# A change to a kernel

A Trainium2 kernel in Tile. Each change is traced through the code before it is run; then its result is given, and at the end why.

## The inputs

From the reference program:

~~~python
D_MODEL = 1024
BATCH = 1
SEQ = 1024
DEPTH = 1
MEM_LEN = 256
NORM_EPS = 1e-6
HALF_STEP = 0.5
D_FF = 2816
RWKV_HEADS = 8
RWKV_HEAD_DIM = 64
RWKV_WIDTH = RWKV_HEADS * RWKV_HEAD_DIM
DECAY_LORA = 64
AAA_LORA = 64
GATE_LORA = 128
RWKV_GN_EPS = 64e-5
RWKV_SIZES = (RWKV_WIDTH, RWKV_WIDTH, RWKV_WIDTH, DECAY_LORA, AAA_LORA, GATE_LORA)
RWKV_COLS = 3 * RWKV_WIDTH + DECAY_LORA + AAA_LORA + GATE_LORA
SWA_Q_HEADS = 8
SWA_KV_HEADS = 2
SWA_GROUP = SWA_Q_HEADS // SWA_KV_HEADS
SWA_HEAD_DIM = 64
SWA_SIZES = (SWA_Q_HEADS * SWA_HEAD_DIM, SWA_KV_HEADS * SWA_HEAD_DIM, SWA_KV_HEADS * SWA_HEAD_DIM)
SWA_COLS = SWA_Q_HEADS * SWA_HEAD_DIM + 2 * SWA_KV_HEADS * SWA_HEAD_DIM
WINDOW = 128
BLOCK = 128
ROPE_THETA = 500000.0
ROPE_DIM = SWA_HEAD_DIM // 4
MEM_HEADS = 4
MEM_HEAD_DIM = 128
MEM_WIDTH = MEM_HEADS * MEM_HEAD_DIM
N_BRANCH = 3
BRANCH_WIDTH = 512
IN_SIZES = (RWKV_COLS, SWA_COLS, MEM_WIDTH, N_BRANCH * D_MODEL)
NEG_INF = -1e30
~~~

The reference program's inputs, by name, type and shape:

~~~text
x: float32 [1, 1024, 1024]
mem: float32 [1, 256, 1024]
positions: int32 [1, 1024]
ffn1_pre_g: float32 [1, 1024]
ffn1_w_in: float32 [1, 1024, 5632]
ffn1_w_out: float32 [1, 2816, 1024]
ffn1_post_g: float32 [1, 1024]
mix_pre_g: float32 [1, 1024]
w_in: float32 [1, 1024, 6144]
gate_b: float32 [1, 3072]
rwkv_mu: float32 [1, 1792]
rwkv_w0: float32 [1, 512]
rwkv_w_up: float32 [1, 64, 512]
rwkv_a0: float32 [1, 512]
rwkv_a_up: float32 [1, 64, 512]
rwkv_g_up: float32 [1, 128, 512]
rwkv_k_k: float32 [1, 512]
rwkv_k_a: float32 [1, 512]
rwkv_r_k: float32 [1, 8, 64]
rwkv_gn_g: float32 [1, 512]
rwkv_gn_b: float32 [1, 512]
swa_sinks: float32 [1, 8]
mem_norm_g: float32 [1, 1024]
mem_w_kv: float32 [1, 1024, 1024]
w_branch: float32 [1, 3, 512, 1024]
w_out: float32 [1, 1024, 1024]
mix_post_g: float32 [1, 1024]
ffn2_pre_g: float32 [1, 1024]
ffn2_w_in: float32 [1, 1024, 5632]
ffn2_w_out: float32 [1, 2816, 1024]
ffn2_post_g: float32 [1, 1024]
~~~

## The kernel

This version passes the check below. Parts that the changes do not touch are left out, as marked.

~~~python
import contextlib
import numpy as np
import concourse.bacc as bacc
import concourse.bass as bass
import concourse.tile as tile
from concourse import mybir
from concourse.bass_utils import run_bass_kernel_spmd
F32 = mybir.dt.float32
F32R = mybir.dt.float32r
I32 = mybir.dt.int32
ALU = mybir.AluOpType
ACT = mybir.ActivationFunctionType
AXX = mybir.AxisListType.X
P = 128
T = 1024
TH = 512
D = 1024
KD = D // P
DFF = 2816
KF = DFF // P
MEM = 256
EPS = 1e-6
KP = KF // 2
OUT_FORMS = (("b11", 0), ("b21", 1), ("t2", "s2"), ("t3", "s3"), ("t4", 3), ("t1", "s1"), ("b22", "s4"))
B_FORM = {b: i for i, (b, _) in enumerate(OUT_FORMS)}
SUMS = ("s1", "s2", "s3", "s4")
LAST_FORM = len(OUT_FORMS) - 1
FIRST = {"ffn1": 9, "ffn2": 13}
PINS = {"ffn1": (78,), "ffn2": (42, 114), "outs": (12,), "mixer": (27, 132), "projection": (21,)}
MIX_FIRST = (12, 13, 8, 4)
FILL = (18, 19, 14, 15)
HALVES = ((0, 0, TH), (1, 0, TH))
TAIL = ((1, 0, TH // 2), (1, TH // 2, TH))
NPAIR = 4
MAIN_PSUM = ("po", "px", "py", "pr", "pgate", "pq", "pb", "pw")
OPS = 8
KEEP = KP - OPS
RAWS = 5
SCRATCH = 1024
FORM_TILES = {"ffn1": 8, "ffn2": 12}
# ... lines 41 to 49 stand in the diff
C = 64
NC_ = T // C
DECAY = float(np.exp(-0.5))
GN_EPS = 64e-5
THETA = 500000.0
def _two_pi_parts():
    rest, parts = 2.0 * np.pi, []
    for _ in range(2):
        parts.append(float(np.ldexp(np.floor(np.ldexp(rest, 8 + 11 * len(parts))), -8 - 11 * len(parts))))
        rest -= parts[-1]
    return parts + [float(np.float32(rest))]
# ... lines 61 to 81 left out
class WindowBlock(Block):
# ... lines 83 to 91 left out
    def scores(self):
        nc, V, S, k = self.nc, self.nc.vector, self.nc.scalar, self.k
        before = P if self.b else 0
# ... lines 95 to 97 left out
        for kv in (0, 1):
            for q in (0, 1):
                ps = k.psum("sc")
                rows = slice(q * 64, q * 64 + 64)
                for j in (0, 1):
                    last = self.mm(ps[:, j * n : (j + 1) * n], self.qs[rows, kv * 2 + j], self.kd[kv][rows, kcols])
# ... lines 104 to 119 left out
        V, S, tc, sc, st = self.nc.vector, self.nc.scalar, self.k.tc, self.sc, self.st
# ... lines 121 to 130 left out
    def turn(self):
        self.pt = self.pool.tile([P, 2, 8, P], F32, tag="pt", name="pt", bufs=2)
        for i in (0, 4):
            ps = self.k.psum("ptr")
            for j in range(4):
                last = self.turned(ps[:, j * P : (j + 1) * P], self.sc[:, i + j])
# ... lines 137 to 142 left out
    def values(self):
        ps = self.k.psum("pv")
        parts = (self.vt[:, self.b - 1], self.vd[:, self.b - 1]) if self.b else (self.vt[:, 0],)
# ... lines 146 to 152 left out
class MemoryBlock(Block):
# ... lines 154 to 158 left out
    def scores(self):
        V, S = self.nc.vector, self.nc.scalar
        scale = float(128 ** -0.5)
        banks = []
        st = self.pool.tile([P, 3, 4], F32, tag="mst", name="mst", bufs=2)
        for a in (0, 1):
            ps = self.k.psum("msc")
            for j in (0, 1):
                last = self.mm(ps[:, j * MEM : (j + 1) * MEM], self.qm[:, 2 * a + j], self.km[:, 2 * a + j])
# ... lines 168 to 171 left out
        for i in range(4):
            S.activation(self.pr[:, i], banks[i // 2][:, (i % 2) * MEM : (i % 2 + 1) * MEM], ACT.Exp, scale=scale,
                         bias=st[:, 1, i : i + 1], accum_out=st[:, 2, i : i + 1])
# ... lines 175 to 177 left out
        return last
    def turn(self):
        self.pt = self.pool.tile([P, 4, 2, P], F32, tag="pt", name="mpt", bufs=2)
        for a in (0, 1):
            ps = self.k.psum("mptr")
            for j in (0, 1):
                for kt in (0, 1):
                    last = self.turned(ps[:, (j * 2 + kt) * P : (j * 2 + kt + 1) * P], self.pr[:, 2 * a + j, kt * P : (kt + 1) * P])
            self.copied = [self.nc.scalar.copy(self.pt[:, 2 * a : 2 * a + 2], ps.rearrange("p (j k c) -> p j k c", j=2, k=2))]
        return last
    def values(self):
        ps = self.k.psum("mpv")
        for h in range(4):
            for kt in (0, 1):
                self.mm(ps[:, h * P : (h + 1) * P], self.vm[:, kt, h * P : (h + 1) * P], self.pt[:, h, kt, :], start=kt == 0, stop=kt == 1)
        self.k.y_out(ps, self.y_d, self.b, self.pool)
# ... lines 194 to 200 stand in the diff
    def gate_order(n):
        return [(0, 0)] + [i for j in range(1, n) for i in ((j, 0), (j - 1, 1))] + [(n - 1, 1)]
    def plan(self):
        io, seq = self.io, []
        for f in ("ffn1", "ffn2"):
            items = [(f + "_gate", i) for i in self.gate_order(FIRST[f])] + [(f + "_rest", j) for j in range(FIRST[f])]
            items += [(f + "_pair", j) for j in range(FIRST[f], KF)]
            items += [(f + "_out", (n, q)) for n in range(len(OUT_FORMS)) for q in range(KP)]
            if f == "ffn1":
                seq += items
# ... lines 211 to 218 stand in the diff
                seq += items
        self.seq = seq
        self.held = None
        self.raws = []
        for name, i in seq:
            f, _, kind = name.partition("_")
# ... lines 225 to 227 left out
            if kind == "gate":
                self.raws.append(io[f + "_in"][i[0]][:, i[1] * KH : (i[1] + 1) * KH])
                continue
            strips = [(f + "_in", i), (f + "_in", i + KF)] if kind else [(name, i)]
            self.raws += [io[n][j][:, a : a + KH] for n, j in strips for a in (0, KH)]
        self.raw_pos, self.raw_ready = 0, []
        self.lead, self.urgent = 300, 1000
# ... lines 235 to 246 left out
        bufs = KEEP if pool else OPS
        pool = pool or self.wpool
        hi = pool.tile([P, 4, P], F32R, tag="w_hi", name="w_hi", bufs=bufs)
        self.nc.scalar.copy(hi, x)
        lo = pool.tile([P, 4, P], F32R, tag="w_lo", name="w_lo", bufs=bufs)
        self.split_last = self.nc.vector.tensor_tensor(lo, x, hi.bitcast(F32), ALU.subtract)
        return hi, lo
    def operands(self):
        V = self.nc.vector
        odd = False
        for name, i in self.seq:
            kind = name.partition("_")[2]
            odd = not odd and kind == "gate"
            a1 = self.raw(RAWS - 1 - (kind == "gate" and not odd))
            if kind == "out":
                kept = name == "ffn2_out" and i[0] == LAST_FORM and i[1] < KEEP
# ... lines 263 to 267 left out
            a2 = self.raw(RAWS - 2)
# ... lines 269 to 271 left out
            if kind in ("rest", "pair"):
                b1, b2 = self.raw(RAWS - 3), self.raw(RAWS - 4)
# ... lines 274 to 287 left out
        with self.tc.high_priority(offset=self.lead if lead is None else lead):
# ... lines 289 to 294 left out
    def take(self, name, i, hold=False):
        if not hold:
            self.op_base = self.op_use
        self.prefetch()
        key, op = self.ops_ready.pop(0)
        assert key == (name, i), (key, name, i)
        self.op_use += 1
        return op
# ... lines 303 to 308 left out
    def vec(self, name, j=0):
        o, n = VOFF[name]
        return self.vecs[:, o + j : o + j + 1]
# ... lines 312 to 318 left out
        for i, _ in enumerate(self.project_steps(w, u, outs)):
# ... lines 320 to 326 left out
    def product(self, ps, w, x, first=False, last=False):
        for k in range(KH):
            self.mm3(ps, tuple(t[:, k] for t in w), x[k], first and k == 0, last and k == KH - 1, skip_group_check=True)
    def psum(self, name="mm"):
        tag = "mm" if name in MAIN_PSUM else "bg"
        return self.pmm.tile([P, TH], F32, tag=tag, name=name, bufs=4)
    def rstd(self, sqs, width, pool, n, between):
        nc = self.nc
        V = nc.vector
        keep = self.tc.keep_in_program_order
        nb = n // P
        ps = self.psum("ps_ms")
# ... lines 339 to 341 left out
        m, y, hm, q = (pool.tile([P, 4], F32, tag="rs" + t, name="rs" + t, bufs=2)[:, :nb] for t in "myhq")
        with self.tc.high_priority(offset=self.lead):
# ... lines 344 to 353 left out
        with self.tc.high_priority(offset=self.lead):
# ... lines 355 to 357 left out
    def last_root(self, sqs, pool):
        nc = self.nc
        V, S = nc.vector, nc.scalar
        keep = self.tc.keep_in_program_order
        nb = sqs[0].shape[1] // P
        ps, out = self.psum("ps_ms"), self.psum("ps_rs")
# ... lines 364 to 368 left out
        with self.tc.high_priority(offset=self.lead):
# ... lines 370 to 378 left out
    def inverse_root(self, sq, pool, between=None):
        nc = self.nc
        n = sq.shape[1]
        hi, lo, y = (pool.tile([P, n], t, tag=f"sq{n}", name=name, bufs=4) for t, name in ((F32R, "sq_hi"), (F32R, "sq_lo"), (F32, "rs")))
        ps = self.psum("ps_rs")[:, :n]
        V, S = nc.vector, nc.scalar
        keep = self.tc.keep_in_program_order
        with self.tc.high_priority(offset=self.lead):
# ... lines 387 to 392 left out
        with self.tc.high_priority(offset=self.lead):
# ... lines 394 to 406 left out
    def split(self, x, hi, lo):
        self.nc.scalar.copy(hi, x)
        self.nc.vector.tensor_tensor(lo, x, hi.bitcast(F32), ALU.subtract)
    def sum_squares(self, xs, pool):
        nc = self.nc
        n = xs[0].shape[1]
        acc = None
        for x in xs:
            sq = pool.tile([P, n], F32, tag=f"sq{n}", name="sq", bufs=4)
            nc.scalar.activation(sq, x, ACT.Square)
            if acc is None:
                acc = sq
            else:
                nc.vector.tensor_tensor(acc, acc, sq, ALU.add)
        return acc
    def pre_norm(self, x, part, gname, u, pool):
        h, lo, hi = part
        xs = [t[h][:, lo:hi] for t in x]
        rs = self.inverse_root(self.sum_squares(xs, pool), pool)
# ... lines 426 to 434 stand in the diff
        out = self.new_u()
        for h in (0, 1):
            for k in range(KD):
                out[k][h] = self.qpool.tile([P, TH], F32, tag="acc", name="acc", bufs=16)
        return out
    def project_first(self, u, h, raws):
        for raw, f in zip(raws, MIX_FIRST):
            w, o = self.strip("win", f), self.psum("pr")
            yield from self.project_steps(w, u, {h: o})
            self.nc.scalar.copy(raw[:, 8 + h * TH : 8 + (h + 1) * TH], o)
    def factors_norm(self, xs, part, gname, pool, between=None, then=None):
        h, lo, hi = part
        xs = [x[h][:, lo:hi] for x in xs]
        rs = self.inverse_root(self.sum_squares(xs, pool), pool, between)
        for k in range(KD) if then else (0, 4, 1, 5, 2, 6, 3, 7):
            self.nc.vector.scalar_tensor_tensor(xs[k], xs[k], self.vec(gname, k), rs, ALU.mult, ALU.mult)
# ... lines 451 to 453 left out
        self.fs = {"b11": [], "b21": []}
# ... lines 455 to 463 left out
    def factors_begin(self, pool):
        fs = self.fs
        for n in ("t2", "b22", "t1"):
            fs[n] = [(self.u_tile(), self.u_tile()) for _ in range(KH)]
        self.t2, self.t3 = ([pool.tile([P, TH], F32, tag="t", name="t", bufs=8) for _ in range(KH)] for _ in (0, 1))
    def quarters(self, xs):
        return ([xs[k + a][h] for k in range(KH)] for h in (0, 1) for a in (0, KH))
    def factors_part(self, xs, part, pool):
        V = self.nc.vector
        fs, t2, t3 = self.fs, self.t2, self.t3
        x11, x21, x12, x22 = self.quarters(xs)
# ... lines 475 to 479 left out
        for k in range(KH):
            t1 = pool.tile([P, TH], F32, tag="up" if k < 2 else "m1", name="t1", bufs=2)
            V.tensor_tensor(*cut(t1, x12[k], x11[k]), ALU.subtract)
            self.split(*cut(t1, *fs["t1"][k]))
    def factors_end(self, xs):
        V = self.nc.vector
        fs = self.fs
        x11, x21, x12, x22 = self.quarters(xs)
# ... lines 488 to 492 left out
        for x, n in ((self.t3, "t3"), (x22, "b22"), (self.t2, "t4")):
            for k in range(KH):
                self.split(x[k], *fs[n][k])
    def ffn_in(self, f, x, form_d, first_d, parts, norm):
        nc, V = self.nc, self.nc.vector
        with self.tc.tile_pool(reuse_waits="tile", name="ffn_in", bufs=2) as pool:
# ... lines 499 to 501 left out
            for part in parts:
# ... lines 503 to 506 left out
            for _ in gates:
                pass
            self.log_table, self.up = False, None
            pairs = []
# ... lines 511 to 518 stand in the diff
        nc, fs, sums = self.nc, self.fs, {}
        for j, part in self.gate_order(FIRST[f]):
            if not part:
                sums[j] = self.psum("px")
            w, x = self.take(f + "_gate", (j, part)), fs["b21" if part else "b11"]
            for k in range(KH):
                self.mm3(sums[j], tuple(t[:, k] for t in w), x[k], not part and k == 0, part > 0 and k == KH - 1, skip_group_check=True)
                yield 3
            tag, bufs = ("gate", 6) if part else ("px", 3)
            t = pool.tile([P, TH], F32, tag=tag, name="first", bufs=bufs)
            with self.tc.high_priority(offset=self.urgent):
                nc.scalar.copy(t, sums[j])
            nc.sync.dma_start(first_d[j, part], t)
    def pinned(self):
        n = self.pins.pop(0) if self.pins else None
        if n is None:
            return contextlib.nullcontext()
        while self.gone < n:
            self.gone += next(self.ahead)
        return self.tc.issue_after(self.last_mm.ins)
# ... lines 539 to 550 stand in the diff
        nc, V = self.nc, self.nc.vector
        a11, a12, a21, a22 = a
        with self.tc.issue_after(behind.ins):
            V.tensor_tensor(a22, a21, a22, ALU.add)
# ... lines 555 to 562 stand in the diff
            self.sums_loads("ffn2", q, a)
            yield
            self.sums_made("ffn2", q, a, self.split_last)
    def unit(self):
        if self.units:
            next(self.units, None)
    def out_forms(self, i, first, second, pool, form_d):
        nc, V = self.nc, self.nc.vector
        (b11, b12), (b21, b22) = first, second
        t2, t3, t4 = (pool.tile([P, TH], F32, tag="t", name=n, bufs=8) for n in ("h2", "h3", "h4"))
        V.tensor_tensor(t3, b22, b12, ALU.subtract)
        V.tensor_tensor(t2, t3, b11, ALU.add)
        V.tensor_tensor(b12, b12, b11, ALU.subtract)
        V.tensor_tensor(t4, b21, t2, ALU.subtract)
        for n, t in (("b11", b11), ("b21", b21), ("t2", t2), ("t3", t3), ("t4", t4), ("t1", b12), ("b22", b22)):
            nc.sync.dma_start(form_d[B_FORM[n], i], t)
    def ffn_in_gate(self, name, j, pool):
        nc, fs = self.nc, self.fs
        px, py = self.psum("px"), self.psum("py")
        self.product(px, self.take(name, j), fs["b11"], True)
        x = pool.tile([P, TH], F32, tag="px", name="m1", bufs=3)
        with self.tc.high_priority(offset=self.urgent):
            nc.scalar.copy(x, px)
        self.product(py, self.take(name, j), fs["b21"], True, True)
        g = pool.tile([P, TH], F32, tag="gate", name="g", bufs=6)
        with self.tc.high_priority(offset=self.urgent):
# ... lines 589 to 591 left out
    def ffn_in_pair(self, f, j, pool, first_d):
        nc, fs = self.nc, self.fs
        V = nc.vector
        ahead = j < FIRST[f]
        name = f + ("_rest" if ahead else "_pair")
        if ahead:
            px = self.psum("px")
            m1 = pool.tile([P, TH], F32, tag="m1", name="m1", bufs=2)
            g0 = pool.tile([P, TH], F32, tag="gate", name="g", bufs=6)
            nc.sync.dma_start(m1, first_d[j, 0])
            nc.sync.dma_start(g0, first_d[j, 1])
        else:
            px, _, g0 = self.ffn_in_gate(name, j, pool)
        def out(ps, what):
            t = pool.tile([P, TH], F32, tag="px", name=what, bufs=3)
            with self.tc.high_priority(offset=self.lead):
                if ahead:
                    V.tensor_tensor(t, ps, m1, ALU.add)
                else:
                    nc.scalar.copy(t, ps)
            return t
        pz = self.psum("pz")
# ... lines 614 to 618 left out
        up = pool.tile([P, TH], F32, tag="up", name="up", bufs=2)
        with self.tc.high_priority(offset=self.lead):
            self.up = V.tensor_tensor(up, px, z, ALU.add)
        self.product(pz, self.take(name, j), fs["b22"], last=True)
        g1 = pool.tile([P, TH], F32, tag="gate", name="g", bufs=6)
# ... lines 624 to 639 left out
        return self.forms.tile([P, TH], F32R, tag="form", name="form", bufs=self.form_extra)
# ... lines 641 to 654 left out
        kept = {}
# ... lines 656 to 674 left out
        self.ffn_out(f, LAST_FORM, nxt, acc, part=TAIL[0], kept=kept)
# ... lines 676 to 683 left out
        for _ in self.ffn_out_steps(*args, **kw):
            pass
    def ffn_out_steps(self, f, n, hid, acc, first=0, end=KH, part=(0, 0, TH), kept=None):
        _, lo, hi = part
# ... lines 688 to 702 left out
        add = lambda out, x: self.nc.vector.tensor_tensor(out, ps, x, ALU.add)
# ... lines 704 to 724 left out
        h, lo, hi = part
# ... lines 726 to 733 left out
    def post_norm(self, acc, part, gcol, xr, pool, save=None):
        nc = self.nc
        h, lo, hi = part
        cols = slice(h * TH + lo, h * TH + hi)
        xs = [acc[k][h][:, lo:hi] for k in range(KD)]
        end = save is self.io["out"]
        last = end and cols.stop == T
        with self.tc.high_priority(offset=self.urgent if end else 0):
# ... lines 742 to 745 left out
        rs = self.last_root(sqs, pool) if last else self.inverse_root(sq, pool, self.between)
# ... lines 747 to 755 left out
        nc, io = self.nc, self.io
        V = nc.vector
# ... lines 758 to 785 left out
        self.half_gb = cp.tile([P, 24], F32, name="half_gb")
# ... lines 787 to 802 left out
        before = cp.tile([P, P], F32, name="is_before")
        nc.gpsimd.memset(before, 1.0)
        nc.gpsimd.affine_select(before, before, [[1, P]], ALU.is_gt, 0.0, base=0, channel_multiplier=-1)
# ... lines 806 to 818 left out
        cur, before = (self.chunked(raw[:, i : i + T], out) for i in (8, 7))
# ... lines 820 to 826 left out
        bufs = 1 if tag == "rawl" else len(MIX_FIRST) - 1
        return self.rawpool.tile([P, T + 8], F32R, tag=tag, name=name, bufs=bufs)[:, :T]
    def halves_split(self, name, x, lo):
        hi = self.raw_part("raw", name + "_hi")
# ... lines 831 to 847 left out
    def rwkv_prep(self, u, pool, pk_d, ab_d, bonus_d, att_d):
        nc = self.nc
        V, S = nc.vector, nc.scalar
        keep = self.tc.keep_in_program_order
        t4 = lambda n: pool.tile([P, T], F32, tag="t4", name=n)
# ... lines 853 to 863 left out
        S.activation(self.sg, gd, ACT.Tanh, scale=0.5)
# ... lines 865 to 867 left out
        t4r = lambda n: pool.tile([P, T], F32R, tag="t4", name=n)
# ... lines 869 to 891 left out
        for p in range(NPAIR):
# ... lines 893 to 952 left out
            else:
                within = {3: lambda: made.append(decays(p + 1))} if p + 1 < NPAIR else {}
# ... lines 955 to 957 left out
        for i, f in enumerate(ATT_BLOCKS[:ATT_FIRST]):
            self.att_block(f, u, att_d, lambda: t4("att"), later["k"] if i == ATT_FIRST - 1 else {})
    def rwkv_invert(self, pool, ab_d, inv_d):
        nc = self.nc
        V = nc.vector
        x = pool.tile([P, C, C], F32, name="inv", bufs=1)
        nc.sync.dma_start(x, ab_d.rearrange("c p q s t -> (c p q) s t"))
        for j in range(1, C - 1):
            n = C - 1 - j
            tmp = pool.tile([P, C * C // 4], F32, tag="itmp", name="itmp", bufs=1)
            t = tmp[:, : j * n].rearrange("p (a b) -> p a b", b=n)
            V.tensor_tensor(t, x[:, j : j + 1, j + 1 :].broadcast_to([P, j, n]), x[:, 0:j, j : j + 1].broadcast_to([P, j, n]), ALU.mult)
# ... lines 970 to 976 stand in the diff
        ROWS = (lo, hi)
        W4 = NPAIR * C
        v3 = lambda ps, a=0: ps[:, a : a + W4].rearrange("p (n t) -> p n t", t=C)
        at = lambda ps, p, q, a=0: ps[ROWS[q], a + p * C : a + (p + 1) * C]
        pairs = [(p, q) for p in range(NPAIR) for q in (0, 1)]
# ... lines 982 to 985 left out
        def load(c):
            n = {"f": tile("f", [NPAIR, 5, C], 3), "d": tile("dinv", [NPAIR, C])}
            nc.sync.dma_start(n["f"], pk_d[c])
            for q in (0, 1):
                nc.sync.dma_start(n["d"][ROWS[q]], inv_d[c, :, q].rearrange("p s t -> s p t"))
            n["gz"] = tile("gz", [2, NPAIR, 2, C])
            for t in ("uv", "sv"):
                n[t] = tile(t, [2, NPAIR, C])
# ... lines 994 to 1008 left out
        def masked(n, a):
            for q in (0, 1):
                rows = slice(0, P) if a else ROWS[1 - q]
                V.tensor_tensor(n["gz"][rows, q, :, a, :], n["grams"][q].rearrange("p (n a t) -> p n a t", a=2, t=C)[rows, :, a, :],
                                self.gmask[rows, a : a + 1, :].broadcast_to([rows.stop - rows.start, NPAIR, C]), ALU.mult)
        def turned(n):
            ps = self.psum("bkt")
            for p in range(NPAIR):
                keep(nc.tensor.transpose(ps[:, p * P : (p + 1) * P], both(n["f"][:, p, 0:2, :]), self.ident))
            S.copy(n["bk"], ps.rearrange("p (n q t) -> p n q t", q=2, t=C))
        def out(c, n):
            ps = self.psum("y")
            for p, q in pairs:
                mm(at(ps, p, q), n["uv"][:, q, p, :], n["gz"][:, q, p, 1, :], start=p == 0, stop=False, skip_group_check=True)
            for p, q in pairs:
                self.behind = mm(at(ps, p, q), n["sv"][ROWS[q], q, p, :], n["f"][ROWS[q], p, 3, :], start=False, stop=p == NPAIR - 1, skip_group_check=True)
# ... lines 1025 to 1030 stand in the diff
        grams(n)
        masked(n, 1)
        turned(n)
        before = None
        for c in range(NC_):
            last = c == NC_ - 1
            nxt = None if last else load(c + 1)
            wc = self.wc[:, c, :].rearrange("p n -> p n ()")
            ps = self.psum("z")
# ... lines 1040 to 1042 left out
            z = tile("z", [NPAIR, C])
            V.tensor_copy(z, v3(ps))
            sw = tile("sw", [NPAIR, C])
            for q in (0, 1):
                G.tensor_tensor(sw[ROWS[q]], n["sv"][ROWS[q], q], wc[ROWS[q]].broadcast_to([64, NPAIR, C]), ALU.mult)
            py = out(c - 1, before) if c else self.psum("y")
# ... lines 1049 to 1052 left out
            if not last:
                values(nxt, py)
# ... lines 1055 to 1057 left out
                    mm(at(ps, p, q), n["bk"][:, p, q, :], n["uv"][:, q, p, :])
                t = tile("ts", [NPAIR, C])
                V.tensor_tensor(t, v3(ps), wc.broadcast_to([P, NPAIR, C]), ALU.mult)
                for q in (0, 1):
                    V.tensor_tensor(nxt["sv"][ROWS[q], q], t[ROWS[q]], sw[ROWS[q]], ALU.add)
# ... lines 1063 to 1069 stand in the diff
        keep = self.tc.keep_in_program_order
        rs = pool.tile([P, NPAIR, T], F32, name="yrs", bufs=1)
        fin = lambda name: pool.tile([P, TH], F32, tag="fin", name=name, bufs=3)
        halves = [(p, slice(h * TH, (h + 1) * TH)) for p in range(NPAIR) for h in (0, 1)]
        squares = []
        flat = lambda n: pool.tile([P, NPAIR, 5, C], F32R, tag="f", name=n, bufs=3).rearrange("p n a t -> p (n a t)")
        sg, up = tuple(flat("sg_" + n)[:, :T] for n in ("hi", "lo")), flat("g_up")
        up = up[:, : NPAIR * P], up[:, NPAIR * P : 2 * NPAIR * P]
        def square(i):
            if i < len(halves):
                p, cols = halves[i]
                sq, hi, lo = (pool.tile([P, TH], t, tag=name, name=name, bufs=2) for t, name in ((F32, "ysq"), (F32R, "ysq_hi"), (F32R, "ysq_lo")))
                nc.gpsimd.tensor_tensor(sq, y[:, p, cols], y[:, p, cols], ALU.mult)
                keep(S.activation(hi, y[:, p, cols], ACT.Square))
                V.tensor_tensor(lo, sq, hi.bitcast(F32), ALU.subtract)
# ... lines 1085 to 1097 left out
        for p in range(NPAIR):
            keep(S.activation(rs[:, p], rs[:, p], ACT.Exp, scale=-0.5))
        for h in (0, 1):
            self.split(self.sg[:, h * TH : (h + 1) * TH], *(x[:, h * TH : (h + 1) * TH] for x in sg))
        self.split(self.g_up, *up)
# ... lines 1103 to 1105 left out
        for i, (p, cols) in enumerate(halves):
            bo = fin("bo_in")
            nc.sync.dma_start(bo, bonus_d[p][:, cols])
            r = rs[:, p, cols]
            V.scalar_tensor_tensor(r, y[:, p, cols], self.vec("rwkv_gn_g", p), r, ALU.mult, ALU.mult)
            V.scalar_tensor_tensor(r, r, self.vec("rwkv_gn_b", p), bo, ALU.add, ALU.add)
            pg = self.psum("gup")
            for n, (w, x) in enumerate(((0, 0), (0, 1), (1, 0))):
                end = keep(nc.tensor.matmul(pg, up[w][:, p * P : (p + 1) * P], sg[x][:, cols], start=n == 0, stop=n == 2))
            V.scalar_tensor_tensor(r, pg, 0.25, r, ALU.mult, ALU.mult)
# ... lines 1116 to 1121 stand in the diff
        self.gate_out(g, ps, pool, gate_d)
    def gate_out(self, g, ps, pool, gate_d):
        if self.held is not None:
            self.held.append(lambda: self.gate_out(g, ps, pool, gate_d))
            return
        t = pool.tile([P, T], F32, tag="gate", name="gate", bufs=2)
        for h in (0, 1):
            self.nc.scalar.activation(t[:, h * TH : (h + 1) * TH], ps[h], ACT.Tanh, scale=0.5, bias=self.half_gb[:, g : g + 1])
        self.nc.sync.dma_start(gate_d[g], t)
    def filling(self, u, pool, gate_d, y_d):
        for g in range(GATES_EARLY, 22):
            ps = {h: self.psum("pgate") for h in (0, 1)}
            yield from self.project_steps(self.strip("win", 24 + g), u, ps)
            self.gate_out(g, ps, pool, gate_d)
# ... lines 1136 to 1139 left out
        ws = [self.strip("win", 24 + g, n > 0) for n, g in enumerate(gs)]
        ps = [{h: self.psum("pgate") for h in (0, 1)} for _ in gs]
# ... lines 1142 to 1157 left out
    def start(self, x, pool, km_d, vm_d):
        nc, tc, io = self.nc, self.tc, self.io
        V = nc.vector
# ... lines 1161 to 1165 left out
        strips = []
# ... lines 1167 to 1189 left out
        def keys(h, ks=range(KD)):
# ... lines 1191 to 1219 left out
        ps = col = None
        self.fs = {"b11": [], "b21": []}
# ... lines 1222 to 1233 left out
        rs = pool.tile([P, MEM], F32, name="mem_rs", bufs=1)
# ... lines 1235 to 1246 left out
        nc, io = self.nc, self.io
        V = nc.vector
# ... lines 1249 to 1261 left out
        nc.scalar.activation(cos, n, ACT.Sin, scale=-1.0, bias=self.half_pi)
        V.tensor_scalar(sin, sin, self.rope_c[:, 1:2], None, ALU.mult)
    def rotate(self, x, sw, cos, sin):
        V = self.nc.vector
# ... lines 1266 to 1272 left out
    def att_block(self, f, u, att_d, tile, within={}):
        for i, _ in enumerate(self.att_steps(f, u, att_d, tile, (1,) if f in FILL else (0, 1))):
            if i in within:
                within[i]()
    def att_steps(self, f, u, att_d, tile, halves):
        nc = self.nc
        ps = {h: self.psum("pq") for h in halves}
        yield from self.project_steps(self.strip("win", f), u, ps)
# ... lines 1281 to 1285 left out
    def attention(self, blocks, lumps, others):
        blocks[0].load()
        blocks[1].load()
        self.fill(50, self.behind)
        self.fill(lumps[0], blocks[0].scores())
        for i, (block, n) in enumerate(zip(blocks, lumps)):
            first = n * 2 // 3 if isinstance(block, MemoryBlock) else n // 2
            if i + 1 < len(blocks):
                mm = blocks[i + 1].scores()
                if i + 2 < len(blocks):
                    blocks[i + 2].load()
                self.fill(first, mm)
            else:
                first = 0
            if i:
                blocks[i - 1].values()
            mm = block.turn()
            if i + 1 < len(blocks):
                blocks[i + 1].soft(block.copied)
            for f in others.get(i, ()):
                f()
            self.fill(n - first, mm)
        blocks[-1].values()
# ... lines 1309 to 1320 left out
    def branch(self, i, y, pool, gate_d, mg, halves=(0, 1), between=None):
        for q in range(4):
            w = self.strip("wb", 4 * i + q)
            parts = [(h,) for h in halves] if q == 0 or q == 3 and between else [halves]
# ... lines 1325 to 1333 left out
        V = nc.vector
# ... lines 1335 to 1338 left out
            g = pool.tile([P, TH], F32, tag="gate", name="gin", bufs=4) if i == BRANCHES[2] else self.wide()[:, :n]
# ... lines 1340 to 1352 left out
    def mixer_first(self, u, pool, att_d):
        self.first = [self.raw_tile(f == 12) for f in MIX_FIRST]
        yield from self.project_first(u, 0, self.first)
        for f in FILL:
            yield from self.att_steps(f, u, att_d, lambda: pool.tile([P, TH], F32, tag="gate", name="att", bufs=2), (0,))
        yield from self.project_first(u, 1, self.first)
    def mixer(self, u, cp, close_raws, att_d, gate_d, km_d, vm_d):
        nc, tc, io = self.nc, self.tc, self.io
        pk_d = tc.dram_tile([NC_, P, NPAIR, 5 * C], F32, name="pk_d")
        ab_d = tc.dram_tile([NC_, NPAIR, 2, C, C], F32, name="ab_d")
        inv_d = tc.dram_tile([NC_, NPAIR, 2, C, C], F32, name="inv_d")
        bonus_d = tc.dram_tile([NPAIR, P, T], F32, name="bonus_d")
# ... lines 1365 to 1384 stand in the diff
                self.fill(8, self.solved)
                last()
                self.rwkv_finish(pool, y, bonus_d, y_d[0])
            with tc.tile_pool(reuse_waits="tile", name="att", bufs=1) as ap, tc.tile_pool(name="attw", bufs=2) as pool:
                cos = ap.tile([P, T], F32, name="cos")
                sin = ap.tile([P, T], F32, name="sin")
                kd = [ap.tile([P, T], F32, name=f"kd{i}") for i in (0, 1)]
                vt = ap.tile([P, T // P, P], F32, name="vt")
                vd = ap.tile([P, T // P - 1, P], F32, name="vd")
# ... lines 1394 to 1398 left out
                opened = contextlib.ExitStack()
                self.widepool = opened.enter_context(tc.tile_pool(reuse_waits="tile", name="wide", bufs=4))
                self.units = self.sums_beside()
                values_in = contextlib.ExitStack()
                def tables():
                    for t in sws:
                        nc.gpsimd.memset(t, 0.0)
                    with tc.tile_pool(reuse_waits="tile", name="tables", bufs=1) as p2:
                        self.rope_tables(p2, cos, sin)
                def keys():
                    with tc.tile_pool(reuse_waits="tile", name="kv", bufs=1) as p2:
# ... lines 1410 to 1419 left out
                def load_values():
                    v["pool"] = p2 = values_in.enter_context(tc.tile_pool(reuse_waits="tile", name="v", bufs=1))
                    v["in"] = p2.tile([P, T], F32, name="v_in")
                    nc.sync.dma_start(v["in"], att_d[1])
                def turn_values():
                    for a in (0, 1):
                        ps = self.psum("vtr")
# ... lines 1427 to 1429 left out
                        nc.scalar.copy(vt[:, a * 4 : a * 4 + 4], ps.rearrange("p (b c) -> p b c", c=P))
                    nc.vector.tensor_tensor(vd, vt[:, 1:], vt[:, : T // P - 1], ALU.subtract)
                    values_in.close()
                    self.yin = opened.enter_context(tc.tile_pool(reuse_waits="tile", name="yin", bufs=4))
# ... lines 1434 to 1440 stand in the diff
                opened.close()
                mg = self.mg
        return mg, gate_d, y_d
    def last_branches(self, mg, gate_d, y_d):
        merged = self.new_u()
        with self.tc.tile_pool(reuse_waits="tile", name="branch", bufs=2) as pool:
            tiles = (lambda: pool.tile([P, TH], F32R, tag="y", name="y", bufs=8),
                     lambda: self.qpool.tile([P, TH], F32R, tag="acc", name="y", bufs=16))
            with self.tc.high_priority(offset=self.urgent):
                y = self.load_y(y_d[BRANCHES[2]], tiles, lambda: pool.tile([P, TH], F32, tag="yin", name="yin", bufs=8))
            for h in (0, 1):
                self.added = []
                for _ in self.branch(BRANCHES[2], y, pool, gate_d, mg, (h,)):
                    pass
                for o in range(KD):
                    last = h == 1 and o == KD - 1
# ... lines 1457 to 1463 left out
    def u_by_half(self, dtype):
        out = self.new_u()
        for h in (0, 1):
            for k in range(KD):
                out[k][h] = self.u_tile(dtype)
        return out
    def out_projection(self, merged, acc, h):
        for o in range(KD):
            w = self.strip("wout", o)
            ps = self.psum("pw")
            for k in range(KD):
                self.mm3(ps, self.block(w, k), merged[k][h], k == 0, k == KD - 1)
                yield 3
            self.nc.scalar.copy(acc[o][h], ps)
    def build(self):
        nc, tc, io = self.nc, self.tc, self.io
        with contextlib.ExitStack() as outer, tc.tile_pool(reuse_waits="tile", name="consts", bufs=1) as cp, \
# ... lines 1481 to 1486 stand in the diff
            self.vecs = cp.tile([P, NVEC], F32, name="vecs")
            nc.scalar.dma_start(self.vecs, io["vecs"])
            self.ones = cp.tile([P, 1], F32, name="ones")
            nc.vector.memset(self.ones, 1.0)
            self.post1 = cp.tile([P, 8], F32, name="post1")
# ... lines 1492 to 1502 left out
            att_d = tc.dram_tile([10, P, T], F32, name="att_d")
            h1 = tc.dram_tile([P, KD, T], F32, name="h1")
            h2 = tc.dram_tile([P, KD, T], F32, name="h2")
            gate_d = tc.dram_tile([24, P, T], F32, name="gate_d")
# ... lines 1507 to 1512 stand in the diff
            u = self.new_u()
            with quarters() as self.qpool:
                x = self.acc_tiles()
                with tc.tile_pool(reuse_waits="tile", name="start", bufs=1) as pool:
                    self.start(x, pool, km_d, vm_d)
                self.ffn_in("ffn1", x, form_d, first_d, HALVES[1:], lambda part, pool: self.factors_norm(x, part, "ffn1_pre_g", pool))
                consts, raws = contextlib.ExitStack(), contextlib.ExitStack()
                mixc = consts.enter_context(tc.tile_pool(reuse_waits="tile", name="mixc", bufs=1))
                self.rawpool = raws.enter_context(tc.tile_pool(reuse_waits="tile", name="raws", bufs=len(MIX_FIRST)))
                self.mixer_consts(mixc)
                with tc.tile_pool(reuse_waits="tile", name="ffn_out", bufs=2) as pool, \
                     tc.tile_pool(reuse_waits="tile", name="forms", bufs=8) as self.forms:
                    acc = self.new_u()
                    first = self.mixer_first(u, pool, att_d)
                    for part in self.ffn_outs("ffn1", form_d, acc):
                        if part == HALVES[1]:
                            self.look_ahead(first, PINS["mixer"])
# ... lines 1530 to 1537 left out
            with quarters() as self.qpool:
# ... lines 1539 to 1545 left out
                with tc.tile_pool(reuse_waits="tile", name="out_proj", bufs=2) as pool:
# ... lines 1547 to 1558 left out
                with tc.tile_pool(reuse_waits="tile", name="ffn_out", bufs=2) as pool, \
                     tc.tile_pool(reuse_waits="tile", name="keep", bufs=OPS) as self.keep, \
                     tc.tile_pool(reuse_waits="tile", name="forms", bufs=8) as self.forms:
# ... lines 1562 to 1569 left out
    blocks = w.reshape(KP, 2, P, 2, KH, P).transpose(3, 1, 4, 0, 2, 5)
# ... lines 1571 to 1596 left out
        "win": _strips(g["w_in"][0]),
# ... lines 1598 to 1605 left out
    io = {}
    for name, a in arrays.items():
        io[name] = nc.dram_tensor(f"in_{name}", a.shape, mybir.dt.from_np(a.dtype), kind="ExternalInput").ap()
# ... lines 1609 to 1618 left out
~~~

## The check

Each version is built for the chip and then run in the instruction-level simulator with its race detector on. The run must end, and the outputs must be finite and agree with the reference within bounds. A version can fail by a data race, a semaphore race, a deadlock, NaN or inf, wrong values, a read of memory that it has not written, or a refusal by the build. The simulator fills memory that was never written with NaN and refuses most reads of bytes that still belong to an earlier tile. Tile gives a tile its slot at its first write; tiles of one tag take their slots in the order in which the code first writes them, while other ready work may be reordered; a deadlock over slots is found when the kernel is built.

## Change 1, to the kernel above

~~~diff
--- before.py
+++ after.py
@@ -41,9 +41,12 @@
 KH = KD // 2
 BRANCHES = (0, 2, 1)
 ATT_BLOCKS = (18, 19, 14, 15, 16, 17, 20, 21, 22, 23)
-GATES_EARLY = 10
-LUMPS = (30, 54)
-GATES_FIRST = 8
+GATES_EARLY = 17
+LUMPS = (18, 36)
+GATES_FIRST = 14
+ATT_PAIRS = ((16, 17), (20, 21), (22, 23))
+WIN_PAIRS = ATT_PAIRS + tuple((24 + g, 25 + g) for g in range(0, GATES_FIRST, 2))
+SECOND_UNITS = 8
 ATT_FIRST = 2
 ATT_ROW = {f: i for i, f in enumerate(ATT_BLOCKS)}
 NEG = -1e30
@@ -194,7 +197,12 @@
 class Builder:
     def __init__(self, nc, tc, io):
         self.nc, self.tc, self.io = nc, tc, io
+    def win_halves(self, i):
+        return [self.io["win"][f][:, a : a + KH] for f in WIN_PAIRS[i] for a in (0, KH)]
     def out_strip(self, f, n, q):
+        if f == "win":
+            a1, a2, _, b2 = self.win_halves(n)
+            return (a1, a2, *(self.win_sum_d[n, m] for m in (1, 0, 2, 3)), b2)[q]
         a = OUT_FORMS[n][1]
         return self.sum_d[f][SUMS.index(a), q] if a in SUMS else self.io[f + "_out"][a, q]
     @staticmethod
@@ -211,8 +219,10 @@
                 first = [("win", f) for f in MIX_FIRST]
                 seq += first + [("win", f) for f in FILL] + first
                 seq += [("win", f) for p in range(NPAIR) for f in (4 + p, p, 8 + p) if f not in MIX_FIRST]
-                seq += [("win", j) for j in ATT_BLOCKS]
-                seq += [("win", 24 + g) for g in range(24)]
+                seq += [("win", j) for j in FILL]
+                seq += [("win", 24 + GATES_FIRST)]
+                seq += [("win_out", (i, n)) for i in range(len(WIN_PAIRS)) for n in range(7)]
+                seq += [("win", 24 + g) for g in range(GATES_FIRST + 1, 24)]
                 seq += [("wb", 4 * i + q) for i in BRANCHES + BRANCHES[2:] for q in range(4)]
                 seq += [("wout", o) for o in range(KD)] * 2
             else:
@@ -426,9 +436,9 @@
         for k in range(KD):
             if lo == 0:
                 u[k][h] = self.u_tile(), self.u_tile()
-            t = pool.tile([P, TH], F32, tag="un", name="un", bufs=2)[:, : hi - lo]
-            self.nc.vector.scalar_tensor_tensor(t, xs[k], self.vec(gname, k), rs, ALU.mult, ALU.mult)
-            self.split(t, *(y[:, lo:hi] for y in u[k][h]))
+            self.nc.vector.scalar_tensor_tensor(xs[k], xs[k], self.vec(gname, k), rs, ALU.mult, ALU.mult)
+            self.split(xs[k], *(y[:, lo:hi] for y in u[k][h]))
+            self.nc.sync.dma_start(self.xn_d[:, k, h * TH + lo : h * TH + hi], xs[k])
     def u_tile(self, dtype=F32R):
         return self.upool.tile([P, TH], dtype, tag="u", name="u")
     def acc_tiles(self):
@@ -511,8 +521,13 @@
             for j in range(KF):
                 *pair, made = self.ffn_in_pair(f, j, pool, first_d)
                 pairs.append(pair)
-                if f == "ffn1" and FIRST[f] <= j < FIRST[f] + KP:
-                    self.sums_made(f, j - FIRST[f], self.sums_loads(f, j - FIRST[f], self.sums_tiles(pool)), made)
+                if f == "ffn1" and j >= FIRST[f]:
+                    i = j - FIRST[f]
+                    if i < SECOND_UNITS:
+                        self.sums_made("win", i, self.sums_loads("win", i, self.sums_tiles(pool, f"sq{TH}")), self.up)
+                    what = (f, i) if i < KP else ("win", i - KP + SECOND_UNITS)
+                    if what[0] == f or what[1] < len(WIN_PAIRS):
+                        self.sums_made(*what, self.sums_loads(*what, self.sums_tiles(pool)), made)
                 if j % 2:
                     self.out_forms(j // 2, *pairs[-2:], pool, form_d)
     def gates_begin(self, f, pool, first_d):
@@ -539,12 +554,13 @@
     def look_ahead(self, steps, pins):
         self.ahead, self.pins, self.gone = steps, list(pins), 0
     def sums_loads(self, f, q, a):
+        parts = self.win_halves(q) if f == "win" else [self.io[f + "_out"][n, q] for n in range(4)]
         with self.tc.issue_after(self.loaded.ins):
-            for n, t in enumerate(a):
-                self.nc.sync.dma_start(t, self.io[f + "_out"][n, q])
+            for x, t in zip(parts, a):
+                self.nc.sync.dma_start(t, x)
         return a
-    def sums_tiles(self, pool):
-        return [pool.tile([P, KH, P], F32, tag="ws", name="ws", bufs=4) for _ in range(4)]
+    def sums_tiles(self, pool, tag="ws"):
+        return [pool.tile([P, KH, P], F32, tag=tag, name="ws", bufs=4) for _ in range(4)]
     def wide(self):
         return self.widepool.tile([P, T], F32, tag="wide", name="gin", bufs=4)
     def sums_made(self, f, q, a, behind):
@@ -555,8 +571,8 @@
             V.tensor_tensor(a21, a11, a21, ALU.subtract)
             V.tensor_tensor(a11, a22, a11, ALU.subtract)
             V.tensor_tensor(a12, a12, a11, ALU.subtract)
-        for n, t in zip(SUMS, (a22, a11, a21, a12)):
-            nc.sync.dma_start(self.sum_d[f][SUMS.index(n), q], t)
+        for n, t in enumerate((a22, a11, a21, a12)):
+            nc.sync.dma_start(self.win_sum_d[q, n] if f == "win" else self.sum_d[f][n, q], t)
     def sums_beside(self):
         for q in range(KP):
             a = [t[:, i * TH : (i + 1) * TH].rearrange("p (k c) -> p k c", c=P) for t in (self.wide(), self.wide()) for i in (0, 1)]
@@ -970,7 +986,7 @@
             V.tensor_tensor(x[:, 0:j, j + 1 :], x[:, 0:j, j + 1 :], t, ALU.add)
         V.memset(x.rearrange("p s t -> p (s t)")[:, :: C + 1], 1.0)
         nc.sync.dma_start(inv_d.rearrange("c p q s t -> (c p q) s t"), x)
-    def rwkv_chain(self, pool, pk_d, inv_d, y):
+    def rwkv_chain(self, pool, pk_d, inv_d):
         nc = self.nc
         V, S, G = nc.vector, nc.scalar, nc.gpsimd
         lo, hi = slice(0, 64), slice(64, 128)
@@ -1025,6 +1041,7 @@
             S.copy(y[:, :, c * C : (c + 1) * C], v3(ps))
             return ps
         n = load(0)
+        y = pool.tile([P, NPAIR, T], F32, name="y", bufs=1)
         G.memset(n["sv"][lo, 0], 0.0)
         G.memset(n["sv"][hi, 1], 0.0)
         values(n, self.psum("y"))
@@ -1063,7 +1080,7 @@
                 masked(nxt, 1)
                 turned(nxt)
             before, n = n, nxt
-        return lambda: out(NC_ - 1, before)
+        return y, lambda: out(NC_ - 1, before)
     def rwkv_finish(self, pool, y, bonus_d, ya_d):
         nc = self.nc
         V, S = nc.vector, nc.scalar
@@ -1116,6 +1133,65 @@
             nc.sync.dma_start(ya_d[:, p, cols], r)
             if i % 2:
                 self.fill(10, end)
+    def mix_forms(self, u, pool, parts):
+        V = self.nc.vector
+        tile = lambda: pool.tile([P, TH], F32R, tag="mix_form", name="mix_form", bufs=8 * KH)
+        fs = {"b11": [u[k][0] for k in range(KH)]}
+        for n, h in (("b21", 0), ("b22", 1)):
+            fs[n] = [u[k][h] for k in range(KH, KD)]
+        for n in ("t2", "t1", "t3", "t4"):
+            fs[n] = [(tile(), tile()) for _ in range(KH)]
+        with self.tc.high_priority(offset=self.lead):
+            for k in range(KH):
+                x12, x22, x11, x21 = (parts() for _ in range(4))
+                for t, j, h in ((x12, k, 1), (x22, k + KH, 1), (x11, k, 0), (x21, k + KH, 0)):
+                    self.nc.sync.dma_start(t, self.xn_d[:, j, h * TH : (h + 1) * TH])
+                V.tensor_tensor(x22, x22, x12, ALU.subtract)
+                V.tensor_tensor(x12, x12, x11, ALU.subtract)
+                V.tensor_tensor(x11, x22, x11, ALU.add)
+                V.tensor_tensor(x21, x21, x11, ALU.subtract)
+                for n, x in (("t2", x11), ("t1", x12), ("t3", x22), ("t4", x21)):
+                    self.split(x, *fs[n][k])
+        return fs
+    def win_pair(self, i, fs, parts, out, att_d, gate_d):
+        nc, V = self.nc, self.nc.vector
+        px, py, pz = self.psum("px"), self.psum("py"), self.psum("pz")
+        first, second = out(), out()
+        halves = (slice(0, TH), slice(TH, T))
+        strips = WIN_PAIRS[i]
+        def part(n, form, ps, *flags):
+            self.product(ps, self.take("win_out", (i, n)), fs[form], *flags)
+        def kept(ps):
+            t = parts()
+            with self.tc.high_priority(offset=self.lead):
+                nc.scalar.copy(t, ps)
+            return t
+        def made(n, t, h, ps, x=None):
+            t, f = t[:, halves[h]], strips[n]
+            with self.tc.high_priority(offset=self.lead):
+                if x is not None:
+                    V.tensor_tensor(t, ps, x, ALU.add)
+                if f >= 24:
+                    g = f - 24
+                    nc.scalar.activation(t, ps if x is None else t, ACT.Tanh, scale=0.5, bias=self.half_gb[:, g : g + 1])
+                elif x is None:
+                    nc.scalar.copy(t, ps)
+        part(0, "b11", px, True)
+        x = kept(px)
+        part(1, "b21", py, True, True)
+        made(0, first, 0, py, x)
+        part(2, "t2", px)
+        u1 = kept(px)
+        part(3, "t1", pz, True)
+        z = kept(pz)
+        part(4, "t3", px)
+        made(1, second, 1, px, z)
+        part(5, "b22", pz, False, True)
+        made(0, first, 1, pz, u1)
+        part(6, "t4", px, False, True)
+        made(1, second, 0, px)
+        for f, t in zip(strips, (first, second)):
+            nc.sync.dma_start(gate_d[f - 24] if f >= 24 else att_d[ATT_ROW[f]], t)
     def gate_block(self, g, u, pool, gate_d):
         ps = {h: self.psum("pgate") for h in (0, 1)}
         self.project(self.strip("win", 24 + g), u, ps)
@@ -1365,20 +1441,27 @@
         y_d = [tc.dram_tile([P, 4, T], F32, name=f"y{i}_d") for i in range(3)]
         self.wc = cp.tile([P, NC_, NPAIR], F32, name="wc")
         self.sg = cp.tile([P, T], F32, name="sg")
+        over = contextlib.ExitStack()
+        beside = over.enter_context(tc.tile_pool(reuse_waits="tile", name="mix_parts", bufs=5, side="right"))
+        parts = lambda: beside.tile([P, TH], F32, tag="part", name="part")
         with tc.tile_pool(reuse_waits="tile", name="prep", bufs=8) as pool:
             self.rwkv_prep(u, pool, pk_d, ab_d, bonus_d, att_d)
         close_raws()
         with tc.tile_pool(reuse_waits="tile", name="gates", bufs=2) as gp:
-            with tc.tile_pool(reuse_waits="tile", name="inv", bufs=1) as pool:
+            out = lambda: gp.tile([P, T], F32, tag="gate", name="att", bufs=2)
+            with tc.tile_pool(reuse_waits="tile", name="inv", bufs=1) as pool, \
+                 tc.tile_pool(reuse_waits="tile", name="mix_forms", bufs=1) as forms:
+                fs = self.mix_forms(u, forms, parts)
+                for f in FILL[ATT_FIRST:]:
+                    self.att_block(f, u, att_d, out)
+                self.gate_block(GATES_FIRST, u, gp, gate_d)
                 self.rwkv_invert(pool, ab_d, inv_d)
-            for f in ATT_BLOCKS[ATT_FIRST:]:
-                self.att_block(f, u, att_d, lambda: gp.tile([P, T], F32, tag="gate", name="att", bufs=2))
-            for g in range(GATES_FIRST):
-                self.gate_block(g, u, gp, gate_d)
+                for i in range(len(WIN_PAIRS)):
+                    self.win_pair(i, fs, parts, out, att_d, gate_d)
+            over.close()
             with tc.tile_pool(reuse_waits="tile", name="chain", bufs=2) as pool:
-                y = pool.tile([P, NPAIR, T], F32, name="y", bufs=1)
-                last = self.rwkv_chain(pool, pk_d, inv_d, y)
-                for g in range(GATES_FIRST, GATES_EARLY):
+                y, last = self.rwkv_chain(pool, pk_d, inv_d)
+                for g in range(GATES_FIRST + 1, GATES_EARLY):
                     self.gate_block(g, u, gp, gate_d)
                 self.held = []
                 self.fills, self.missing = self.filling(u, gp, gate_d, y_d), 0
@@ -1434,7 +1517,7 @@
                 nb = T // P
                 blocks = [MemoryBlock(self, pool, b, att_d=att_d, km=km, vm=vm, y_d=y_d[2]) for b in range(nb)]
                 blocks += [WindowBlock(self, pool, b, att_d=att_d, sws=sws, tables=(cos, sin), kd=kd, vt=vt, vd=vd, y_d=y_d[1]) for b in range(nb)]
-                self.attention(blocks, [42, 34] + [LUMPS[0]] * (nb - 2) + [LUMPS[1]] * nb, {0: [tables], 1: [keys], 2: [load_values], 4: [turn_values]})
+                self.attention(blocks, [26, 20] + [LUMPS[0]] * (nb - 2) + [LUMPS[1]] * nb, {0: [tables], 1: [keys], 2: [load_values], 3: [turn_values]})
                 for _ in self.fills:
                     pass
                 assert next(self.units, None) is None
@@ -1481,6 +1564,7 @@
              tc.tile_pool(reuse_waits="tile", name="w", bufs=1) as self.wpool, \
              tc.tile_pool(reuse_waits="tile", name="pmm", bufs=8, space=bass.MemoryType.PSUM) as self.pmm:
             self.sum_d = {f: tc.dram_tile([len(SUMS), KP, P, KH, P], F32, name=f + "_sum_d") for f in ("ffn1", "ffn2")}
+            self.win_sum_d = tc.dram_tile([len(WIN_PAIRS), len(SUMS), P, KH, P], F32, name="win_sum_d")
             self.plan()
             self.log_table, self.units, self.between = False, None, None
             self.pins, self.up, self.added = [], None, []
@@ -1507,6 +1591,7 @@
             km_d = tc.dram_tile([P, 4, MEM], F32, name="km_d")
             vm_d = tc.dram_tile([P, 2, 512], F32, name="vm_d")
             form_d = tc.dram_tile([len(OUT_FORMS), KP, P, TH], F32, name="form_d")
+            self.xn_d = tc.dram_tile([P, KD, T], F32, name="xn_d")
             first_d = tc.dram_tile([max(FIRST.values()), 2, P, TH], F32, name="first_d")
             self.upool = outer.enter_context(tc.tile_pool(reuse_waits="tile", name="u", bufs=32, side="right"))
             quarters = lambda: tc.tile_pool(reuse_waits="tile", name="quarters", bufs=16, side="right")
~~~

### Trace

1. Hunks in order.
 - Constants: GATES_EARLY 17, GATES_FIRST 14, ten WIN_PAIRS.
 - `win_halves`/`out_strip`: weight sources for "win_out".
 - `plan`: a new operand order.
 - `pre_norm`: in-place norm plus a store to `xn_d`; tag "un" goes.
 - `ffn_in`: weight sums for win pairs, on tags "ws" and "sq512".
 - `sums_*`: take "win" and write `win_sum_d`.
 - `rwkv_chain`: allocates `y` itself.
 - `mix_forms`, `win_pair`: 32 "mix_form" tiles, five "part" tiles, PSUM px, py, pz, gate slots.
 - `mixer`: new pools and order.
 - `attention`: fill counts, and turn_values at 3.
 - `build`: two DRAM tiles.

2. Are the weight sums the ones the products want? `win_halves` gives A11, A12 (first strip, K halves) and A21, A22 (second strip). `sums_made` leaves a22=A21+A22=S1, a21=A11-A21=S3, a11=S1-A11=S2, a12=A12-S2=S4. They are stored as (a22, a11, a21, a12), indices 0 to 3 = S1, S2, S3, S4. `out_strip` reads A11, A12, then indices (1, 0, 2, 3) = S2, S1, S3, S4, then A22. The ffn branch now uses `self.sum_d[f][n, q]` with n from enumerate, equal to the old `SUMS.index(n)`.

3. Activation forms: x22 becomes B22-B12=T3, x12 becomes B12-B11=T1, x11 becomes T3+B11=T2, x21 becomes B21-T2. Each instruction reads x11 or x12 before overwriting it: T1 uses the old x11, and x11 is rewritten next. Stored names: t2=x11, t1=x12, t3=x22, t4=x21. "b11", "b21" and "b22" index u at k<4 h0, k>=4 h0 and k>=4 h1, which is right.

4. Products in `win_pair`.
 - px=A11·B11; x copies it.
 - py=A12·B21; first/h0 = py+x = C11.
 - px+=S2·T2 = U2, kept as u1.
 - pz=S1·T1, kept as z.
 - px+=S3·T3; second/h1 = px+z = C22.
 - pz+=S4·B22; first/h1 = pz+u1 = C12.
 - px+=A22·(B21-T2); second/h0 = C21, the sign already inside the form.

 All four blocks are right. Each `V.tensor_tensor(t, ps, x)` has one PSUM input, and Tanh uses the same scale and bias as `gate_out`.

5. Does reading px in mid-accumulation break it? The first product has first=True and later ones have no first flag. px, py and pz are separate one-bank tiles, so no other group's `first_mm` can clear their bits. The Trainium skill's PSUM page says a synchronised read of a partial sum is allowed. Tile orders each copy against the next matmul on that tile. px, py take two of four "mm" slots and pz one of four "bg".

6. Operand order, since `take` asserts its key. After the NPAIR strips the plan has 18, 19, 14, 15, then strip 38, then ten pairs × seven, then gates 15 to 23. Consumers: prep takes `ATT_BLOCKS[:2]` = 18, 19; mixer takes `FILL[2:]` = 14, 15; `gate_block(14)` is strip 38; then pairs (0,0) to (9,6); chain gates 15, 16; filling 17 to 21; the remaining strips 22 and 23 by lines partly left out. The pairs cover gates 0 to 13 and strips 16, 17, 20 to 23. Nothing is missing or doubled.

7. Who writes `win_sum_d`? FIRST["ffn1"]=9, so j=9..21 gives i=0..12. i=0..7 writes win 0..7. i=0..10 also writes ffn1 0..10. i=11 gives ("win", 8) and i=12 gives ("win", 9). All ten pairs are written in `ffn_in`, well before their operands are loaded in the mixer. The tile exists before `plan()` builds the read patterns. `self.up` is the Vector add of that pair's `ffn_in_pair`, so it is not None.

8. Does tag f"sq{TH}" clash? `[P, KH, P]` F32 is 2048 bytes, like `[P, 512]`, and bufs=4 is the same. The norm precedes the pair loop. Each set of four is freed by its own stores, whose inputs are four loads and five adds with no later dependency. No slot cycle arises.

9. `xn_d`: `pre_norm` normalises xs[k] in place, splits the same tile, and stores columns `h*TH+lo : h*TH+hi`. The halves tile 0..1023 of each k. Could a residual need the old value? `post_norm` has a `save` target and build makes `h1` in DRAM; the callers' lines are left out. The save of xs, if it reads the tile, is ordered before the overwrite by Tile. The printed code shows no later read of acc.

10. Slots. "mix_form": four names × four k × two = 32 = 8*KH. "part": each k takes four of five, freed after its splits; a pair holds at most x, u1, z. "gate" has two slots: a pair's first and second take both, first written in parts 1 and 4. The next pair's first needs only the earlier first's slot, freed by its store after part 5. No wait points backwards.

11. Pools: `beside` is on the right over u and closes after inv and forms, which are on the left. `close_raws()` precedes the opening of gates, so no stack is crossed.

12. Space in the inv phase, visible part: u 64 KiB, w_hi/w_lo 32, raw strips 10 if five of 2 KiB, x and itmp 20, mix_form 64, part 10, gates 8. That is 208 KiB before the constants. The SBUF page gives 224 active less a 16 KiB descriptor scratch. `SCRATCH = 1024` suggests a smaller scratch here, which would leave about 15 KiB for sg (4 KiB) and the small constants. The use of SCRATCH and the full constants are left out, so the total cannot be formed; a real risk remains.

13. `y` in the chain is allocated before the first call of `out`, which alone writes it. It is returned to `rwkv_finish` with the pool still open.

14. Can fills now reach a branch too early? The fill counter is left out, so assume about 48 units per gate: gates 17 to 21 give 240, gates 22 and 23 another 96. Fills by the opening of `yin` at index 3 are 124+50+26+26+20+18+12 = 276, past gates 17 to 21 but below 240+48 = 288, where half 0 of gates 22 and 23 ends and `yin` is first used. By the last MemoryBlock's values about 372 are spent, while branch 2 starts beyond 336 plus branch 0. y_d[0] is complete after about 124. Turned values are needed only from index 8, after others[3]; load_values at 2 comes before it.

15. The units generator: its callers are left out. The printed gate path contains no `unit()`, so fewer gates in filling does not visibly starve it.

16. Weighing: algebra, order, writers and slots all close. The riskiest new access is the read of `win_sum_d` by "win_out"; it closes by `("win", i - KP + SECOND_UNITS)`, which completes pairs 8 and 9. The space of step 12 is the remaining doubt. The forecast is a pass.

Verdict before the run: it passes the check (chance of passing: 77 in 100).

### Result

The version passed the check. It also gave the right result on a Trainium2 chip.

## Why change 1 passed

A near version produced NaN or inf:

~~~text
NonfiniteError: ffn1_sum_d_66 has 65536 nan elements, 100%
~~~

From that version to this one:

~~~diff
--- before.py
+++ after.py
@@ -527,5 +527,5 @@
                         self.sums_made("win", i, self.sums_loads("win", i, self.sums_tiles(pool, f"sq{TH}")), self.up)
                     what = (f, i) if i < KP else ("win", i - KP + SECOND_UNITS)
-                    if what[1] < len(WIN_PAIRS):
+                    if what[0] == f or what[1] < len(WIN_PAIRS):
                         self.sums_made(*what, self.sums_loads(*what, self.sums_tiles(pool)), made)
                 if j % 2:
~~~

The easiest break is in `ffn_in`, where one index counts two kinds of unit. `KP = KF // 2` is 11, so ffn1 needs sums for i = 0 to 10; there are ten `WIN_PAIRS`, indices 0 to 9. With `FIRST["ffn1"]` = 9 and 22 trips, i runs 0 to 12. The first call makes win 0 to 7. The second makes ffn1 0 to 10, then, at i = 11 and 12, win 8 and 9. `if what[0] == f or what[1] < len(WIN_PAIRS):` keeps the limit of ten off the ffn1 units.

The near version had only `what[1] < len(WIN_PAIRS)`. At i = 10, `what` is ("ffn1", 10), and 10 < 10 is false, so `sum_d["ffn1"][n, 10]` was never written. `out_strip` still reads q = 10 for the forms s1 to s4. One such block is 128 × 4 × 128 = 65536 elements, which agrees with the message: 65536 NaN elements, 100%, in `ffn1_sum_d_66`. The likely reader is one of those loads; the message names no instruction. The deciding rule, from the check's statement, is that unwritten memory holds NaN. The kernel before the change was protected by `FIRST[f] <= j < FIRST[f] + KP`, which admits all 11.

The trace in hindsight. The forecast was right. Step 7 decided it: it counted ffn1 0 to 10 as well as win 0 to 9; of these the near version lacked only ffn1 10.

Step 8 is false in "five adds": the printed `sums_made` has four `tensor_tensor` instructions, one add and three subtracts. Step 6 misnames "the remaining strips 22 and 23": those are gates 22 and 23, strips 46 and 47, while strips 22 and 23 belong to the pairs.

Step 12's total rested on guesses about `SCRATCH` and the raw strips; the pass settles that the build found space. Step 14's 48 units per gate and step 15's callers rest on left-out lines, as do step 9's callers of `pre_norm`; the pass and the right result on the chip settle those doubts for this version.

To carry over. When one loop index is made to serve two lists of different length, run its last trips and check that each list's guard tests only that list's length, so every block read later is written.
